# Attention scores rotate over three PSUM banks instead of two, with filler matmuls removed

A Trainium2 kernel in raw Bass, reviewed for correctness before it was run.

## The reference

~~~python
import math
import jax, jax.numpy as jnp
from jax import lax
import numpy as np
D_MODEL = 1024
BATCH = 1
SEQ = 512
DEPTH = 2
MIX_WIDTH = D_MODEL
ATTN_HEAD_DIM = 128
ATTN_HEADS = (MIX_WIDTH // 2) // ATTN_HEAD_DIM
ATTN_WIDTH = ATTN_HEADS * ATTN_HEAD_DIM
IDX_HEADS = 8
IDX_HEAD_DIM = 64
TOPK_MAX = 256
LRU_WIDTH = MIX_WIDTH - ATTN_WIDTH
LRU_BLOCKS = 8
LRU_BLOCK = LRU_WIDTH // LRU_BLOCKS
CONV_WIDTH = 4
LRU_C = 8.0
D_FF = 4 * D_MODEL
ROPE_THETA = 10000.0
Q_BLOCK = 128
LN_EPS = 1e-5
N_MOD = 6
SPLIT_SIZES = (ATTN_WIDTH, ATTN_WIDTH, ATTN_WIDTH,
               IDX_HEADS * IDX_HEAD_DIM, IDX_HEAD_DIM, IDX_HEADS,
               LRU_WIDTH, LRU_WIDTH)
IN_COLS = sum(SPLIT_SIZES)
kernel_name = "hymba_dsa_rglru_deepnorm_adaln"
def _deepnorm_alpha():
    return (2.0 * DEPTH) ** 0.25
def _deepnorm_beta():
    return (8.0 * DEPTH) ** -0.25
def layer_norm(x, g, b):
    xf = x.astype(jnp.float32)
    mu = jnp.mean(xf, -1, keepdims=True)
    var = jnp.mean(jnp.square(xf - mu), -1, keepdims=True)
    y = (xf - mu) * lax.rsqrt(var + LN_EPS) * g.astype(jnp.float32) + b.astype(jnp.float32)
    return y.astype(x.dtype)
def rms_norm(x, g):
    xf = x.astype(jnp.float32)
    y = xf * lax.rsqrt(jnp.mean(jnp.square(xf), -1, keepdims=True) + LN_EPS) * g.astype(jnp.float32)
    return y.astype(x.dtype)
def rope_tables(positions, dim):
    inv = ROPE_THETA ** (-jnp.arange(0, dim, 2, dtype=jnp.float32) / dim)
    ang = positions.astype(jnp.float32)[..., None] * inv
    return jnp.cos(ang)[:, :, None, :], jnp.sin(ang)[:, :, None, :]
def apply_rope(x, cos, sin):
    x1, x2 = jnp.split(x.astype(jnp.float32), 2, axis=-1)
    y = jnp.concatenate([x1 * cos - x2 * sin, x2 * cos + x1 * sin], axis=-1)
    return y.astype(x.dtype)
def dsa_attention(q, k, v, qi, ki, wi):
    B, L = q.shape[0], q.shape[1]
    topk = min(TOPK_MAX, L // 4)
    qb = min(Q_BLOCK, L)
    nblk = L // qb
    def to_blocks(a):
        return a.reshape((B, nblk, qb) + a.shape[2:]).swapaxes(0, 1)
    t_blocks = jnp.arange(L, dtype=jnp.int32).reshape(nblk, qb)
    key_pos = jnp.arange(L, dtype=jnp.int32)
    scale = ATTN_HEAD_DIM ** -0.5
    ki32 = ki.astype(jnp.float32)
    def block(args):
        q_b, qi_b, wi_b, t_b = args
        causal = key_pos[None, :] <= t_b[:, None]
        rel = jax.nn.relu(jnp.einsum('bthd,bsd->bths', qi_b.astype(jnp.float32), ki32))
        idx_score = jnp.einsum('bths,bth->bts', rel, wi_b.astype(jnp.float32))
        idx_score = jnp.where(causal[None], idx_score, -jnp.inf)
        _, sel = lax.top_k(idx_score, topk)
        valid = sel <= t_b[None, :, None]
        k_sel = jax.vmap(lambda kb, ib: kb[ib])(k, sel)
        v_sel = jax.vmap(lambda vb, ib: vb[ib])(v, sel)
        s = jnp.einsum('bthd,btkhd->bhtk', q_b, k_sel).astype(jnp.float32) * scale
        s = jnp.where(valid[:, None], s, -jnp.inf)
        p = jax.nn.softmax(s, axis=-1).astype(v.dtype)
        return jnp.einsum('bhtk,btkhd->bthd', p, v_sel)
    out = lax.map(block, (to_blocks(q), to_blocks(qi), to_blocks(wi), t_blocks))
    return out.swapaxes(0, 1).reshape(B, L, -1)
def causal_depthwise_conv(x, w, b):
    S = x.shape[1]
    xp = jnp.pad(x, ((0, 0), (CONV_WIDTH - 1, 0), (0, 0)))
    y = b
    for j in range(CONV_WIDTH):
        y = y + xp[:, j:j + S] * w[j]
    return y
def _lin_combine(left, right):
    a1, b1 = left
    a2, b2 = right
    return a1 * a2, a2 * b1 + b2
def rg_lru(xc, w_a, b_a, w_x, b_x, lam):
    B, S, _ = xc.shape
    xf = xc.astype(jnp.float32)
    xb = xf.reshape(B, S, LRU_BLOCKS, LRU_BLOCK)
    r = jax.nn.sigmoid(jnp.einsum('bsnc,ncd->bsnd', xb, w_a.astype(jnp.float32)).reshape(B, S, -1)
                       + b_a.astype(jnp.float32))
    i = jax.nn.sigmoid(jnp.einsum('bsnc,ncd->bsnd', xb, w_x.astype(jnp.float32)).reshape(B, S, -1)
                       + b_x.astype(jnp.float32))
    log_a = -LRU_C * r * jax.nn.softplus(-lam.astype(jnp.float32))
    a = jnp.exp(log_a)
    u = jnp.sqrt(-jnp.expm1(2.0 * log_a)) * (i * xf)
    _, h = lax.associative_scan(_lin_combine, (a, u), axis=1)
    return h.astype(xc.dtype)
def setup_inputs(seed: int = 0) -> dict:
    key = jax.random.key(seed)
    ks = jax.random.split(key, 24)
    f32 = jnp.float32
    beta = _deepnorm_beta()
    L = DEPTH
    def nrm(k, shape, std):
        return jax.random.normal(k, shape, f32) * std
    x = jax.random.normal(ks[0], (BATCH, SEQ, D_MODEL), f32)
    c = jax.random.normal(ks[1], (BATCH, D_MODEL), f32)
    positions = jnp.broadcast_to(jnp.arange(SEQ, dtype=jnp.int32)[None, :], (BATCH, SEQ))
    w_mod = nrm(ks[2], (L, D_MODEL, N_MOD * D_MODEL), 0.1 * D_MODEL ** -0.5)
    b_mod = nrm(ks[3], (L, N_MOD * D_MODEL), 0.01)
    col_scale = np.ones((IN_COLS,), np.float32)
    col_scale[2 * ATTN_WIDTH:3 * ATTN_WIDTH] = beta
    w_in = nrm(ks[4], (L, D_MODEL, IN_COLS), D_MODEL ** -0.5) * jnp.asarray(col_scale)
    conv_w = nrm(ks[5], (L, CONV_WIDTH, LRU_WIDTH), CONV_WIDTH ** -0.5)
    conv_b = nrm(ks[6], (L, LRU_WIDTH), 0.01)
    w_gate_a = nrm(ks[7], (L, LRU_BLOCKS, LRU_BLOCK, LRU_BLOCK), LRU_BLOCK ** -0.5)
    b_gate_a = nrm(ks[8], (L, LRU_WIDTH), 0.01)
    w_gate_x = nrm(ks[9], (L, LRU_BLOCKS, LRU_BLOCK, LRU_BLOCK), LRU_BLOCK ** -0.5)
    b_gate_x = nrm(ks[10], (L, LRU_WIDTH), 0.01)
    u = jax.random.uniform(ks[11], (L, LRU_WIDTH), f32, 0.9, 0.999)
    a0 = u ** (1.0 / LRU_C)
    lru_lambda = jnp.log(a0) - jnp.log1p(-a0)
    g_attn_out = 1.0 + nrm(ks[12], (L, ATTN_WIDTH), 0.02)
    g_lru_out = 1.0 + nrm(ks[13], (L, LRU_WIDTH), 0.02)
    w_out = nrm(ks[14], (L, MIX_WIDTH, D_MODEL), MIX_WIDTH ** -0.5 * beta)
    ln1_g = 1.0 + nrm(ks[15], (L, D_MODEL), 0.02)
    ln1_b = nrm(ks[16], (L, D_MODEL), 0.02)
    w_up = nrm(ks[17], (L, D_MODEL, D_FF), D_MODEL ** -0.5)
    w_down = nrm(ks[18], (L, D_FF, D_MODEL), D_FF ** -0.5 * beta)
    ln2_g = 1.0 + nrm(ks[19], (L, D_MODEL), 0.02)
    ln2_b = nrm(ks[20], (L, D_MODEL), 0.02)
    return {"x": x, "c": c, "positions": positions,
            "w_mod": w_mod, "b_mod": b_mod, "w_in": w_in,
            "conv_w": conv_w, "conv_b": conv_b,
            "w_gate_a": w_gate_a, "b_gate_a": b_gate_a,
            "w_gate_x": w_gate_x, "b_gate_x": b_gate_x, "lru_lambda": lru_lambda,
            "g_attn_out": g_attn_out, "g_lru_out": g_lru_out, "w_out": w_out,
            "ln1_g": ln1_g, "ln1_b": ln1_b, "w_up": w_up, "w_down": w_down,
            "ln2_g": ln2_g, "ln2_b": ln2_b}
def reference(x, c, positions, w_mod, b_mod, w_in, conv_w, conv_b, w_gate_a, b_gate_a,
              w_gate_x, b_gate_x, lru_lambda, g_attn_out, g_lru_out, w_out,
              ln1_g, ln1_b, w_up, w_down, ln2_g, ln2_b):
    B, S, _ = x.shape
    alpha = _deepnorm_alpha()
    split_at = [int(v) for v in np.cumsum(SPLIT_SIZES)[:-1]]
    cos_a, sin_a = rope_tables(positions, ATTN_HEAD_DIM)
    cos_i, sin_i = rope_tables(positions, IDX_HEAD_DIM)
    c_act = jax.nn.silu(c)
    for l in range(DEPTH):
        mod = (c_act @ w_mod[l] + b_mod[l])[:, None, :]
        sh1, sc1, g1, sh2, sc2, g2 = jnp.split(mod, N_MOD, axis=-1)
        h = x * (1.0 + sc1) + sh1
        p = h @ w_in[l]
        q, k, v, qi, ki, wi, xr, yg = jnp.split(p, split_at, axis=-1)
        q = apply_rope(q.reshape(B, S, ATTN_HEADS, ATTN_HEAD_DIM), cos_a, sin_a)
        k = apply_rope(k.reshape(B, S, ATTN_HEADS, ATTN_HEAD_DIM), cos_a, sin_a)
        v = v.reshape(B, S, ATTN_HEADS, ATTN_HEAD_DIM)
        qi = apply_rope(qi.reshape(B, S, IDX_HEADS, IDX_HEAD_DIM), cos_i, sin_i)
        ki = apply_rope(ki[:, :, None, :], cos_i, sin_i)[:, :, 0, :]
        wi = wi * (IDX_HEADS ** -0.5)
        attn_out = dsa_attention(q, k, v, qi, ki, wi)
        xc = causal_depthwise_conv(xr, conv_w[l], conv_b[l])
        lru_out = rg_lru(xc, w_gate_a[l], b_gate_a[l], w_gate_x[l], b_gate_x[l], lru_lambda[l])
        lru_out = lru_out * jax.nn.gelu(yg, approximate=True)
        merged = jnp.concatenate([rms_norm(attn_out, g_attn_out[l]),
                                  rms_norm(lru_out, g_lru_out[l])], axis=-1)
        mix = merged @ w_out[l]
        x = layer_norm(alpha * x + (1.0 + g1) * mix, ln1_g[l], ln1_b[l])
        h2 = x * (1.0 + sc2) + sh2
        ff = jnp.square(jax.nn.relu(h2 @ w_up[l])) @ w_down[l]
        x = layer_norm(alpha * x + (1.0 + g2) * ff, ln2_g[l], ln2_b[l])
    return x
_drawn_inputs = setup_inputs
def setup_inputs(seed=0):
    import zlib
    import numpy as np
    out = dict(_drawn_inputs(seed))
    spreads = {}
    factors = {'b_gate_a': 8.0, 'b_gate_x': 8.0, 'g_attn_out': 5.32, 'g_lru_out': 5.283}
    for name, (base, spread) in spreads.items():
        noise = np.random.default_rng([zlib.crc32(name.encode()), seed]).standard_normal(out[name].shape)
        drawn = base * np.exp(spread * noise) if base else spread * noise
        out[name] = __import__('jax').numpy.asarray(drawn.astype(out[name].dtype))
    for name, factor in factors.items():
        out[name] = (out[name] * factor).astype(out[name].dtype)
    return out
~~~

## The kernel before

This version passed the check below.

Parts that the change does not touch are left out, as marked.

~~~python
import numpy as np
import concourse.bass as bass
from concourse import mybir
from contextlib import ExitStack
F32 = mybir.dt.float32
F32R = mybir.dt.float32r
I32 = mybir.dt.int32
ALU = mybir.AluOpType
ACT = mybir.ActivationFunctionType
AX_X = mybir.AxisListType.X
P = 128
DEPTH, D, T, DFF = 2, 1024, 512, 4096
DK = D // P
TT = T // P
HEADS, DH = 4, 128
IDX_HEADS, IDX_DH = 8, 64
TOPK = min(256, T // 4)
AW = HEADS * DH
LW = D - AW
LT = LW // P
CONV = 4
LRU_C = 8.0
LN_EPS = 1e-5
ALPHA = (2.0 * DEPTH) ** 0.25
THETA = 10000.0
SCALE = DH ** -0.5
BIG = 3.0e38
TAKEN = -3.4e38
MASKED = 2.0 ** 100
COL = {}
_at = 0
for _name, _n in (("q", AW), ("k", AW), ("v", AW), ("qi", IDX_HEADS * IDX_DH), ("kiwi", IDX_DH + IDX_HEADS),
                  ("xr", LW), ("yg", LW)):
    COL[_name] = _at
    _at += _n
KIWI = IDX_DH + IDX_HEADS
PRE = ["qi", "xr", "v", "k", "q", "yg", "out0", "out1"]
CHUNK = ["up0", "up1", "down0", "down1"]
NC = DFF // D
PAIRS = 4
GROUPS = len(PRE) + NC * len(CHUNK)
OUT_ORDER = [4, 5, 6, 7, 0, 1, 2, 3]
HALF = DK * 4 // 2
RIGHT_ORDER = [1, 2, 3, 0]
MR = 2
LN_FILL = 14
POOL_LO = ("q", "yg", "out0")
VEC = {}
_at = 0
for _name, _n in (("b_mod", 6 * DK), ("conv_w", CONV * LT), ("conv_b", LT), ("b_gate_a", LT), ("b_gate_x", LT),
                  ("lru_lambda", LT), ("g_attn_out", HEADS), ("g_lru_out", LT), ("ln1_g", DK), ("ln1_b", DK),
                  ("ln2_g", DK), ("ln2_b", DK)):
    VEC[_name] = (_at, _n)
    _at += _n
NV = _at
MODS_NEXT = 2 * DK
MODS_LATE = 4 * DK
NEXT_PAIRS, LATE_PAIRS, MOD_PAIRS = DK, 2 * DK, 3 * DK
FIRST_STAGES = DK // 2
MOD_ROWS = LATE_PAIRS // 2
QUAD = 32
QUADS = P // QUAD
UNITS = [(i, h) for i in range(TT) for h in range(HEADS)]
IDX = [(i, h) for i in range(1, TT) for h in range(IDX_HEADS)]
_pre = {b: [n + str(b) for n in PRE[:6]] for b in range(4)}
for _b in (0, 1):
    _pre[_b] += [f"o{i}" for i in range(TT) if i % 2 == _b]
for _b in (2, 3):
    _pre[_b] += [f"pt{u}" for u in range(len(UNITS)) if u % 2 == _b - 2]
for _b in range(4):
    _pre[_b] += [f"out0{_b}"]
_pre[4] = (["kiwi", "wi"] + [f"vt{m}" for m in range(HEADS)] + [f"gr{m}" for m in range(LT)] +
           ["lms", "lrb", "out10", "sums", "rb"])
_pre[5] = ([f"idx{u}" for u in range(0, len(IDX), 2)] + [f"gi{m}" for m in range(0, LT)] +
           [f"s{u}" for u in range(0, 16, 2)] + ["at0", "at2", "out11", "mb"])
_pre[6] = [f"idx{u}" for u in range(1, len(IDX), 2)] + [f"s{u}" for u in range(1, 16, 2)] + ["at1", "at3", "out12"]
_pre[7] = ["out13"]
_chunk = {b: [f"up0{b}", f"down0{b}"] for b in range(4)}
for _b in range(4):
    _chunk[4 + _b] = [f"up1{_b}", f"down1{_b}"]
_post = {b: [] for b in range(8)}
_post[4], _post[5] = ["sums_b", "rb_b"], ["mb_b"]
def uses_before(b, name, l, c=None):
    per = len(_pre[b]) + NC * len(_chunk[b]) + len(_post[b])
    if c is not None:
        return l * per + c * len(_chunk[b]) + (len(_pre[b]) + _chunk[b].index(name) + 1)
    if name in _post[b]:
        return l * per + (len(_pre[b]) + NC * len(_chunk[b]) + _post[b].index(name) + 1)
    return l * per + (_pre[b].index(name) + 1)
RING = 4
RING_TILES = [f"qi{m}" for m in range(4)] + ["kiwi", "kiwi_swapped"] + [n + str(m) for n in "vkq" for m in range(HEADS)]
def ring_of(name, m=""):
    return RING_TILES.index(f"{name}{m}") % RING
def group_at(name, l, c=None):
    if c is None:
        return l * GROUPS + PRE.index(name)
    return l * GROUPS + c * len(CHUNK) + (len(PRE) + CHUNK.index(name))
def bank_set(name):
    return 4 if name in ("out1", "up1", "down1") else 0
ACC_AT = {1: 0, 2: 2 * P, 3: 5 * P}
def trunk_kernel(nc, A, out):
    ctx = ExitStack()
    with ctx:
        top = [(nc.sbuf_base + 63) // 64 * 64]
        def place(nbytes):
            at = top[0]
            top[0] += (nbytes + 31) // 32 * 32
            assert top[0] <= nc.sbuf_usable_end, (top[0], nc.sbuf_usable_end)
            return at
        def sb(name, shape, dt=F32, at=None):
            n = 4 * int(np.prod(shape[1:]))
            return nc.alloc_sbuf_tensor_at(name, shape, dt, offset=place(n) if at is None else at)
        K2 = 4 * T
# ... lines 114 to 207 left out
        banks = [ctx.enter_context(nc.psum_tensor(f"bank{b}", [P, T], F32)) for b in range(8)]
        def sem(name):
            return ctx.enter_context(nc.semaphore(name))
# ... lines 211 to 352 left out
        def _(pool):
# ... lines 354 to 372 left out
            def layer(l):
# ... lines 374 to 379 left out
                def low_part(name, p):
                    g = group_at(name, l)
                    pool.wait_ge(lo_turn, l * len(POOL_LO) * PAIRS + POOL_LO.index(name) * PAIRS + (p + 1))
                    pool.wait_ge(hi_split, g * PAIRS + (p + 1))
                    pool.wait_ge(lo_split, g * PAIRS + (PAIRS + p))
# ... lines 385 to 401 left out
                def next_loads(c):
                    for n in range(2):
                        pool.wait_ge(mod_used, l * MOD_PAIRS + c * 2 + (NEXT_PAIRS + LATE_PAIRS + n + 1 - MR))
                        pool.dma_start(mod_raw[:, n, :, :], A["w_mod"][l + 1, :, bass.ds(c * T + 2 * n * P, 2 * P)]
                                       .rearrange("(k p) n -> p k n", p=P)).then_inc(mod_in[n], 16)
                def sums(at):
                    for m in range(1, DK - 1):
                        pool.wait_ge(ln_sq_s, at * DK + (m + 1))
# ... lines 410 to 412 left out
                if l < DEPTH - 1:
                    next_loads(0)
                sums(l * 2)
                if l < DEPTH - 1:
                    with pool.Fori(0, NC - 1) as c:
                        next_loads(c + 1)
                sums(l * 2 + 1)
            layers(pool, layer)
            for k, n in enumerate(RIGHT_ORDER):
# ... lines 422 to 425 left out
        def _(pe):
# ... lines 427 to 434 left out
            def turn_vectors():
                pe.wait_ge(p_in_small, 16 * (len(VEC) - 1))
                for l in range(DEPTH):
                    last = turn(banks[0][:, l * P:l * P + NV], stage[0:NV, l, :], ident[0:NV, 0:NV])
                last.then_inc(p_pe, 1)
            def first_strips(s):
# ... lines 441 to 443 left out
                for half in range(2):
                    pe.wait_ge(first_mod_in[2 * s + half], 16)
                    for kk in range(DK):
                        at = kk % QUADS * QUAD
                        last = mm(banks[7][at:at + MOD_ROWS, half * 2 * P:(half + 1) * 2 * P],
                                  csil_w[:, kk, MOD_ROWS - 1:2 * MOD_ROWS - 1], first_mod[2 * s + half][:, kk, :],
                                  start=(half == 0 and kk < QUADS), stop=(half == 1 and kk >= DK - QUADS))
                    last.then_inc(mod_used, 1)
                pe.wait_ge(x_in[s], 16)
# ... lines 453 to 471 left out
            def late_mod(l, n):
# ... lines 473 to 477 left out
                for kk in range(DK):
                    at = kk % QUADS * QUAD
                    o = banks[7][at:at + MOD_ROWS, n % 2 * 2 * P:(n % 2 + 1) * 2 * P]
                    last = mm(o, csil_w[:, kk, MOD_ROWS - 1 - row:2 * MOD_ROWS - 1 - row], mod_raw[:, n % MR, kk, :],
                              start=(n == 0 and kk < QUADS), stop=(n == LATE_PAIRS - 1 and kk >= DK - QUADS))
                last.then_inc(mod_used, 1)
            def group(name, l, hi, lo, ready, c=None, order=range(DK), mods_before=None, spaced=False, between=None):
# ... lines 485 to 494 left out
                for upto, steps in parts:
                    for n, (p, s, m) in enumerate(steps):
# ... lines 497 to 502 left out
                        if m == 0:
                            ready(kk, 2 * p + s)
                        if p == 0 and s == 0:
                            pe.wait_ge(free_s[set_ + m], uses_before(set_ + m, f"{name}{m}", l, c))
                            if m == 3 and mods_before is not None:
                                pe.wait_ge(mods_out, mods_before)
                        wh, wl = (w[:, p, s, m * P:(m + 1) * P] for w in (w_hi, w_lo))
                        o = banks[set_ + m][:, :]
                        first, fin = p == 0 and s == 0, p == PAIRS - 1 and s == 1
                        mm(o, wh, hi(kk), start=first, stop=False)
                        mm(o, wh, lo(kk), start=False, stop=False)
                        last = mm(o, wl, hi(kk), start=False, stop=fin)
                        if fin:
                            last.then_inc(full_s[set_ + m], 1)
                        elif p < PAIRS - 1 and s == 1 and m == 3:
                            last.then_inc(pair_used, 1)
            def a_high(kk):
# ... lines 520 to 540 left out
            def idx_scores(i, l, heads=range(IDX_HEADS)):
                pe.wait_ge(rope_done, l * 13 + 5)
                for h in heads:
                    u = IDX.index((i, h))
                    pe.wait_ge(free_s[5 + u % 2], uses_before(5 + u % 2, f"idx{u}", l))
                for h in heads:
                    u = IDX.index((i, h))
                    b, rows = 5 + u % 2, slice(h % 2 * IDX_DH, (h % 2 + 1) * IDX_DH)
                    mm(banks[b][:, 0:(i + 1) * P], qi[rows, h // 2, i * P:(i + 1) * P],
                       ki[rows, 0:(i + 1) * P], start=True, stop=True).then_inc(full_s[b], 1)
            def spread(b, name, l, src):
# ... lines 552 to 554 left out
                last.then_inc(full_s[b], 1)
            def keep_busy(n, b=6):
                for _ in range(n):
                    mm(banks[b][:, :], ident_r[:, :], ident_r[:, :].unsqueeze(1).broadcast_to([P, TT, P]), start=True, stop=True)
# ... lines 559 to 567 left out
            def last_norm(l, n):
                def add(col, src, first=False, stop=False):
                    for t in range(TT):
                        last = mm(banks[4][:, col + t:col + t + 1], src[:, t * P:(t + 1) * P], ones_d[:, 0:1],
                                  start=first and t == 0, stop=stop and t == TT - 1)
                    return last
                pe.wait_ge(ln_s_s, n)
# ... lines 575 to 591 left out
            def layer_norm(l, tail, n):
                def add(col, src, first=False, stop=False):
                    for t in range(TT):
                        last = mm(banks[4][:, col + t:col + t + 1], src[:, t * P:(t + 1) * P], ones_d[:, 0:1],
                                  start=first and t == 0, stop=stop and t == TT - 1)
                    return last
                pe.wait_ge(ln_q_s, n * (DK - 2) + 2)
                pe.wait_ge(free_s[4], uses_before(4, "sums" + tail, l))
                add(TT, ln_q, first=True)
                pe.wait_ge(free_s[6], uses_before(6, "down12", l, NC - 1) + 1 if tail else uses_before(6, "out12", l) + 1)
                keep_busy(3)
                pe.wait_ge(ln_s_s, n)
                add(0, ln_s)
                pe.wait_ge(ln_sq_s, n * DK)
                add(TT, ln_sq[:, (DK - 1) % 2, :], stop=True).then_inc(full_s[4], 1)
                pe.wait_ge(free_s[5], uses_before(5, "mb" + tail, l))
                mm(banks[5][:, :], ones_d[:, :], ln_s[:, :], start=True, stop=True).then_inc(full_s[5], 1)
                pe.wait_ge(roots_ready, l * 3 + (3 if tail else 2))
                spread(4, "rb" + tail, l, stat[:, 3, :])
                keep_busy(LN_FILL)
            def layer(l):
                def turn_mods():
# ... lines 614 to 648 left out
                        last.then_inc(full_s[4], 1)
                    return run
                def turn_wi():
                    pe.wait_ge(free_s[4], uses_before(4, "kiwi", l) + 1)
                    pe.wait_ge(free_s[4], uses_before(4, "wi", l))
                    for n in range(TT):
                        last = turn(banks[4][:, n * IDX_HEADS:(n + 1) * IDX_HEADS],
                                    ring[64:64 + IDX_HEADS, ring_of("kiwi"), n * P:(n + 1) * P],
                                    ident[64:64 + IDX_HEADS, 64:64 + IDX_HEADS])
                    last.then_inc(full_s[4], 1)
                group("xr", l, a_high, a_low, nothing, between={
                    **dict(zip((20, 23, 26, 29), (idx_pair(1, j) for j in range(IDX_HEADS // 2)))),
                    HALF - 1: turn_wi, HALF: lambda: late_mod(l, 2)})
                late_mod(l, 3)
                group("v", l, a_high, a_low, nothing, between={
                    **{4 * j + 2: idx_pair(2, j) for j in range(IDX_HEADS // 2)},
                    **{HALF + 4 * j + 2: idx_pair(3, j) for j in range(IDX_HEADS // 2)}, HALF: lambda: late_mod(l, 4)})
                late_mod(l, 5)
                group("k", l, a_high, a_low, nothing, between={
                    **dict(zip((2, 6, 11, 15), map(turn_v, range(HEADS)))),
                    HALF + 1: lambda: late_mod(l, 6)})
                late_mod(l, 7)
                def gate_pair(m):
                    def run():
                        pe.wait_ge(gate_in, l * 64 + 64)
                        pe.wait_ge(conv_done, l * LT + (m + 1))
                        for g, (b, name) in enumerate(((4, f"gr{m}"), (5, f"gi{m}"))):
                            pe.wait_ge(free_s[b], uses_before(b, name, l))
                            mm(banks[b][:, :], blk[:, g, m, :], xc[:, m, :], start=True, stop=True).then_inc(full_s[b], 1)
                    return run
                group("q", l, a_high, a_low, nothing, between={
                    **{6 + 6 * m: gate_pair(m) for m in range(LT)}, HALF: lambda: late_mod(l, 8)})
                late_mod(l, 9)
                group("yg", l, a_high, a_low, nothing, between={HALF: lambda: late_mod(l, 10)})
                late_mod(l, 11)
                def scores(u):
                    i, h = UNITS[u]
                    b = 5 + u % 2
                    pe.wait_ge(free_s[b], uses_before(b, f"s{u}", l))
                    o = banks[b][:, 0:(i + 1) * P]
                    mm(o, q[:, h, i * P:(i + 1) * P], k[:, h, 0:(i + 1) * P], start=True, stop=False)
                    pe.wait_ge(mask_ready, l * TT + (i + 1))
                    mm(o, ident_r[:, :], mask_of(i), start=False, stop=True).then_inc(full_s[b], 1)
                def turned(u):
                    i, h = UNITS[u]
                    b = 2 + u % 2
                    pe.wait_ge(free_s[5 + u % 2], uses_before(5 + u % 2, f"s{u}", l) + 1)
                    pe.wait_ge(free_s[b], uses_before(b, f"pt{u}", l))
                    for j in range(i + 1):
                        last = turn(banks[b][:, j * P:(j + 1) * P], probs[:, u % 3, j * P:(j + 1) * P], ident[:, :])
                    last.then_inc(full_s[b], 1)
                def values(u):
                    i, h = UNITS[u]
                    b = i % 2
                    pe.wait_ge(free_s[2 + u % 2], uses_before(2 + u % 2, f"pt{u}", l) + 1)
                    if h == 0:
                        pe.wait_ge(free_s[b], uses_before(b, f"o{i}", l))
                    for j in range(i + 1):
                        last = mm(banks[b][:, h * DH:(h + 1) * DH], probs_t[:, u % 2, j * P:(j + 1) * P],
                                  v[:, j, h * DH:(h + 1) * DH], start=(j == 0), stop=(j == i))
                    last.then_inc(full_s[b] if h == HEADS - 1 else pv_done, 1)
                def lru_sums():
                    pe.wait_ge(sq_added, l * (LT - 1) + (LT - 1))
                    pe.wait_ge(free_s[4], uses_before(4, "lms", l))
                    for t in range(TT):
                        last = mm(banks[4][:, t:t + 1], sq_l[:, 0, t * P:(t + 1) * P], ones_d[:, 0:1], start=True, stop=True)
                    last.then_inc(full_s[4], 1)
                late_mod(l, 12)
                pe.wait_ge(rope_done, l * 13 + 13)
                pe.wait_ge(free_s[4], uses_before(4, "lms", l))
                scores(0)
                scores(1)
                for u in range(len(UNITS)):
                    if u == 6:
                        late_mod(l, 13)
                    if u + 2 < len(UNITS):
                        scores(u + 2)
                    if u == 15:
                        lru_sums()
                    if u < 8:
                        keep_busy(2, 4)
                    turned(u)
                    if u >= 1:
                        values(u - 1)
                values(len(UNITS) - 1)
                def turn_tile(i):
                    def run():
                        b = 5 + i % 2
                        pe.wait_ge(root_diag_s, l * TT + (i + 1))
                        pe.wait_ge(free_s[b], uses_before(b, f"at{i}", l))
                        for h in range(HEADS):
                            last = mm(banks[b][:, h * P:(h + 1) * P], an[:, i, h * DH:(h + 1) * DH], root_diag[:, i % 2, :],
                                      start=True, stop=True)
                        last.then_inc(full_s[b], 1)
                    return run
                late_mod(l, 14)
                turn_tile(0)()
                turn_tile(1)()
                pe.wait_ge(roots_ready, l * 3 + 1)
                spread(4, "lrb", l, mix_root[:, 0:TT])
                late_mod(l, 15)
                group("out0", l, mix_hi, mix_lo, mix_ready(l * (5 * DK)), order=OUT_ORDER, between={10: turn_tile(2), 12: turn_tile(3)})
                turn_mods()
                group("out1", l, mix_hi, mix_lo, nothing, order=OUT_ORDER, mods_before=l * (NC + 1) + 2, spaced=True)
                layer_norm(l, "", l * 2 + 1)
                def chunk(l, c, last):
                    group("up0", l, a_high, a_low, a_ready(l * 2 * DK + DK), c)
                    group("up1", l, a_high, a_low, nothing, c)
                    group("down0", l, b_high, b_low, b_ready(l * (5 * DK) + DK + c * DK), c)
                    if l < DEPTH - 1:
                        pe.wait_ge(free_s[7], uses_before(7, "down13", l, c))
                        for n in range(2):
                            summed_pair(2 * n, mod_raw[:, n, :, :],
                                        l * NEXT_PAIRS + c * 2 + (n + 1))
                    group("down1", l, b_high, b_low, nothing, c, spaced=last, between={HALF: turn_left} if last and l == DEPTH - 1 else None,
                          mods_before=l * (NC + 1) + c + 3 if l < DEPTH - 1 else None)
                chunks(pe, l, chunk)
                if l < DEPTH - 1:
# ... lines 767 to 771 left out
        def _(act):
# ... lines 773 to 858 left out
            def layer(l):
# ... lines 860 to 919 left out
                def idx_relu(i, heads=range(IDX_HEADS)):
                    if (i, heads[0]) == IDX[0]:
                        act.wait_ge(a_lo_s, l * 2 * DK + (DK + 2))
                    for h in heads:
                        u = IDX.index((i, h))
                        b = 5 + u % 2
                        act.wait_ge(full_s[b], uses_before(b, f"idx{u}", l) + 1)
                        act.wait_ge(idx_acc, l * len(IDX) + (u + 1))
                        af(rel[:, u % 2, 0:(i + 1) * P], banks[b][:, 0:(i + 1) * P], ACT.Relu).then_inc(free_s[b], 1)
                split_hi("v", l, 0)
# ... lines 930 to 954 left out
                idx_relu(3, range(4, 8))
                v_out_first()
                split_hi("k", l, PAIRS - 1)
                for p in range(PAIRS):
                    for m in ((0, 1), (2,), (3,), ())[p]:
                        vt_out(m)
                    if p < PAIRS - 1:
                        split_hi("q", l, p)
                def k_out():
                    for m in range(HEADS):
                        rope_tile("k", k[:, m, :], m)
                k_out()
                split_hi("q", l, PAIRS - 1)
                def q_out():
                    for m in range(HEADS):
                        rope_tile("q", q[:, m, :], m, SCALE)
                def gate_out(m):
                    for b, name, dst, bias in ((4, "gr", th, "b_gate_a"), (5, "gi", gi, "b_gate_x")):
                        act.wait_ge(full_s[b], uses_before(b, f"{name}{m}", l) + 1)
                        af(dst[:, m, :], banks[b][:, :], ACT.Sigmoid, bias=vcol(bias, m)).then_inc(free_s[b], 1)
                split_hi("yg", l, 0)
                gate_out(0)
                gate_out(1)
                split_hi("yg", l, 1)
                gate_out(2)
                gate_out(3)
                split_hi("yg", l, 2)
                q_out()
                split_hi("yg", l, PAIRS - 1)
                slot(l, "out0", yg_out)
                def decay(m):
                    act.wait_ge(free_s[4], uses_before(4, f"gr{m}", l) + 1)
                    af(lru_a[:, m, :], th[:, m, :], ACT.Exp, scale=neg_sp[:, m:m + 1]).then_inc(decay_done, 1)
                    act.wait_ge(decay_done, l * LT + (m + 1))
                    af(th[:, m, :], th[:, m, :], ACT.Tanh, scale=vcol("lru_lambda", m)).then_inc(lru_exp, 1)
                def expo(u):
                    i, h = UNITS[u]
                    b, n = 5 + u % 2, (i + 1) * P
                    act.wait_ge(attn_max, l * 16 + (u + 1))
                    if u >= 3:
                        b3 = 2 + (u - 3) % 2
                        act.wait_ge(full_s[b3], uses_before(b3, f"pt{u - 3}", l) + 1)
                    af(probs[:, u % 3, 0:n], banks[b][:, 0:n], ACT.Exp, bias=negm[:, u:u + 1],
                       accum_out=rsum[:, u:u + 1]).then_inc(free_s[b], 1)
                def probs_turned(u):
                    i, h = UNITS[u]
                    b = 2 + u % 2
                    act.wait_ge(full_s[b], uses_before(b, f"pt{u}", l) + 1)
                    if u >= 2:
                        i2, h2 = UNITS[u - 2]
                        if h2 == HEADS - 1:
                            act.wait_ge(full_s[i2 % 2], uses_before(i2 % 2, f"o{i2}", l) + 1)
                        else:
                            act.wait_ge(pv_done, l * 12 + (3 * i2 + h2 + 1))
                    n = (i + 1) * P
                    af(probs_t[:, u % 2, 0:n], banks[b][:, 0:n], ACT.Copy).then_inc(free_s[b], 1)
                def attn_squares(i):
                    b = i % 2
                    act.wait_ge(free_s[b], uses_before(b, f"o{i}", l) + 1)
                    af(ring[:, i, :], an[:, i, :], ACT.Square, accum_out=attn_ss[:, i:i + 1]).then_inc(attn_sq, 1)
                def mix_roots(n, lo, hi):
                    act.wait_ge(var_done, n)
                    af(mix_var[:, lo:hi], mix_var[:, lo:hi], ACT.Sqrt).then_inc(root_done, 1)
                for u in range(len(UNITS)):
                    expo(u)
                    if u >= 1:
                        probs_turned(u - 1)
                    if u < LT:
                        decay(u)
                    if u == 5:
                        for m in range(LT):
                            act.wait_ge(lru_m, l * LT + (m + 1))
                            af(th[:, m, :], th[:, m, :], ACT.Sqrt).then_inc(lru_sqrt, 1)
                    if u in (7, 11, 15):
                        attn_squares(u // HEADS - 1)
                    if 9 <= u < 9 + LT:
                        m = u - 9
                        act.wait_ge(lru_out, l * LT + (m + 1))
                        af(sq_l[:, m, :], xc[:, m, :], ACT.Square).then_inc(sq_ready, 1)
                probs_turned(len(UNITS) - 1)
                mix_roots(l * 4 + 1, 0, 2 * TT - 1)
                attn_squares(TT - 1)
# ... lines 1037 to 1109 left out
        def _(ve):
# ... lines 1111 to 1165 left out
            def fold_gains(blk, shift, scale, g, b):
                G, B, RG, RB = (gains[:, 4 * blk + n, :] for n in range(4))
# ... lines 1168 to 1210 left out
            def split_lo(name, l, p, c=None):
                g = group_at(name, l, c)
                if name == "out1" and p == 0:
                    ve.wait_ge(lo_split, g * PAIRS + PAIRS)
                ve.wait_ge(hi_split, g * PAIRS + (p + 1))
# ... lines 1216 to 1260 left out
            def ln_stats(l, tail, n):
                ve.wait_ge(full_s[4], uses_before(4, "sums" + tail, l) + 1)
                v_.tensor_copy(stat[:, 0:2, :].rearrange("p a t -> p (a t)"), banks[4][:, 0:2 * TT]).then_inc(free_s[4], 1)
                ve.wait_ge(free_s[4], uses_before(4, "sums" + tail, l) + 1)
                step(tt(stat[:, 2, :], stat[:, 0, :], stat[:, 0, :], ALU.mult))
                step.settle()
# ... lines 1267 to 1270 left out
                v_.reciprocal(stat[:, 3, :], stat[:, 2, :]).then_inc(roots_ready, 1)
                ve.wait_ge(full_s[5], uses_before(5, "mb" + tail, l) + 1)
                center(0)
                center(1)
                ve.wait_ge(full_s[4], uses_before(4, "rb" + tail, l) + 1)
            def residual(l, name, m, gate, c=None):
                b = bank_set(name) + m % 4
# ... lines 1278 to 1280 left out
            def ln_sum(l, name, m, c=None):
# ... lines 1282 to 1285 left out
                else:
                    step.settle()
                    ins = tt(ln_s[:, :], ln_s[:, :], x[:, m, :], ALU.add)
                    if m == (DK - 2 if name == "down1" and l == DEPTH - 1 else DK - 1):
                        ins.then_inc(ln_s_s, 1)
                    else:
# ... lines 1292 to 1300 left out
            def layer(l):
# ... lines 1302 to 1342 left out
                def idx_add(i, heads):
                    if (i, heads[0]) == IDX[0]:
                        ve.wait_ge(free_s[4], uses_before(4, "wi", l) + 1)
                    for h in heads:
                        u = IDX.index((i, h))
                        b = 5 + u % 2
                        n = (i + 1) * P
                        ve.wait_ge(free_s[b], uses_before(b, f"idx{u}", l) + 1)
                        if h:
                            ve.wait_ge(idx_acc, l * len(IDX) + (2 + u))
                        stt(acc_of(i), rel[:, u % 2, 0:n], wi[:, i, h:h + 1],
                            acc_of(i) if h else causal[:, (TT - 1 - i) * P:TT * P], ALU.mult, ALU.add).then_inc(idx_acc, 1)
                rounds = [0]
                per = TOPK // 8
                def topk(upto):
                    for r in range(rounds[0], upto):
                        i = 1 + r // per
                        if r % per == 0:
                            ve.wait_ge(idx_acc, l * len(IDX) + (2 + i * IDX_HEADS))
                            ve.sem_inc(dve_step, 1)
                            step.n += 1
# ... lines 1364 to 1415 left out
                masks()
                split_lo("k", l, 3)
                for p, rounds_ in enumerate((13, 17, 21, 25)):
                    ve.sem_inc(lo_turn, 1)
                    topk(rounds_)
                def lru_gated(m):
                    ve.wait_ge(free_s[5], uses_before(5, f"gi{m}", l) + 1)
                    ve.wait_ge(conv_done, l * LT + (m + 1))
                    step(tt(xc[:, m, :], xc[:, m, :], gi[:, m, :], ALU.mult))
                def lru_input(m):
                    ve.wait_ge(lru_exp, l * LT + (m + 1))
                    ve.wait_ge(lru_squared, l * LT + (m + 1))
                    stt(th[:, m, :], lru_a2[:, m, :], 1.0, th[:, m, :], ALU.add, ALU.mult).then_inc(lru_m, 1)
                def lru_scan(m):
                    ve.wait_ge(lru_sqrt, l * LT + (m + 1))
                    step(tt(th[:, m, :], th[:, m, :], xc[:, m, :], ALU.mult))
                    step.settle()
                    step(v_.tensor_tensor_scan(gi[:, m, :], lru_a[:, m, :], th[:, m, :], 0.0, ALU.mult, ALU.add))
                    step.settle()
                    tt(xc[:, m, :], gi[:, m, :], yg[:, m, :], ALU.mult).then_inc(lru_out, 1)
                def k_out():
                    for m in range(HEADS):
                        rope("k", m, k[:, m, :], cos_m, sin_m)
                def q_out():
                    for m in range(HEADS):
                        rope("q", m, q[:, m, :], cos_m, sin_m)
                topk(26)
                k_out()
                for p, rounds_ in enumerate((29, 32, 34, 36)):
                    ve.sem_inc(lo_turn, 1)
                    topk(rounds_)
                q_out()
                for p, rounds_ in enumerate((39, 42, 45, 47)):
                    ve.sem_inc(lo_turn, 1)
                    topk(rounds_)
                def row_max(u):
                    i, h = UNITS[u]
                    b = 5 + u % 2
                    ve.wait_ge(full_s[b], uses_before(b, f"s{u}", l) + 1)
                    v_.reduce_max(negm[:, u:u + 1], banks[b][:, 0:(i + 1) * P], AX_X, negate=True).then_inc(attn_max, 1)
                def attn_tile(i):
                    b, us = i % 2, slice(i * HEADS, (i + 1) * HEADS)
                    for u in (i * HEADS + 2, i * HEADS + 3):
                        ve.wait_ge(free_s[5 + u % 2], uses_before(5 + u % 2, f"s{u}", l) + 1)
                    step(v_.reciprocal(rinv[:, us], rsum[:, us]))
                    ve.wait_ge(full_s[b], uses_before(b, f"o{i}", l) + 1)
                    step.settle()
                    tt(by_head(an[:, i, :]), by_head(banks[b][:, :]), rinv[:, us].unsqueeze(2).broadcast_to([P, HEADS, DH]),
                       ALU.mult).then_inc(free_s[b], 1)
                for u in range(len(UNITS)):
                    row_max(u)
                    topk(3 * per)
                    if u < 2:
                        lru_gated(2 * u)
                        lru_gated(2 * u + 1)
                    if 1 <= u < 1 + LT:
                        lru_input(u - 1)
                    elif 6 <= u < 6 + LT:
                        lru_scan(u - 6)
                    if 11 <= u < 11 + LT - 1:
                        m = u - 10
                        ve.wait_ge(sq_ready, l * LT + (m + 1))
                        if m > 1:
                            ve.wait_ge(sq_added, l * (LT - 1) + (m - 1))
                        tt(sq_l[:, 0, :], sq_l[:, 0, :], sq_l[:, m, :], ALU.add).then_inc(sq_added, 1)
                    if u in (6, 10, 14):
                        attn_tile((u - 6) // HEADS)
                def mix_vars(n):
                    if n == 1:
                        ve.wait_ge(full_s[4], uses_before(4, "lms", l) + 1)
                        step(ts(mix_var[:, 0:TT], banks[4][:, 0:TT], D / LW, LN_EPS, ALU.mult, ALU.add))
                        ve.wait_ge(attn_sq, l * TT + (TT - 1))
                        step(ts(mix_var[:, TT:2 * TT - 1], attn_ss[:, 0:TT - 1], 1.0 / AW, LN_EPS, ALU.mult, ALU.add))
                        step.settle()
                        ve.sem_inc(free_s[4], 1)
                        ve.sem_inc(var_done, 1)
                    else:
                        ve.wait_ge(attn_sq, l * TT + TT)
                        ts(mix_var[:, 2 * TT - 1:2 * TT], attn_ss[:, TT - 1:TT], 1.0 / AW, LN_EPS,
                           ALU.mult, ALU.add).then_inc(var_done, 1)
                def mix_recips(n, lo, hi):
# ... lines 1497 to 1503 left out
                def lru_merge(m):
                    ve.wait_ge(full_s[4], uses_before(4, "lrb", l) + 1)
                    stt(xc[:, m, :], xc[:, m, :], vcol("g_lru_out", m), banks[4][:, :], ALU.mult, ALU.mult).then_inc(m_full, 1)
                def lru_low(m):
# ... lines 1508 to 1572 left out
                def chunk(l, c, last):
# ... lines 1574 to 1590 left out
                    def down_out(j):
                        def run():
                            for m in range(4 * j, 4 * j + 4):
                                residual(l, f"down{j}", m, 5, c)
                                if last and (m < DK - 1 or l < DEPTH - 1):
                                    ln_sum(l, f"down{j}", m, c)
                        return run
# ... lines 1598 to 1663 left out
ROUND = 1.5 * 2.0 ** 23
TWO_PI = (6.28125, 0.001934051513671875, 2 * np.pi - 6.28125 - 0.001934051513671875)
PI_IN = 3.1415925
INS = ["x", "c", "positions", "w_mod", "b_mod", "w_in", "conv_w", "conv_b", "w_gate_a", "b_gate_a", "w_gate_x",
# ... lines 1668 to 1675 left out
def kernel(**inputs):
# ... lines 1677 to 1680 left out
    for name, a in [(n, inputs[n]) for n in INS] + [("freq", rope_frequencies())]:
        a = np.ascontiguousarray(a)
        arrays[f"in_{name}_dram"] = a
        args[name] = nc.dram_tensor(f"in_{name}_dram", a.shape, mybir.dt.from_np(a.dtype), kind="ExternalInput").ap()
    out = nc.dram_tensor("out_dram", (1, T, D), F32, kind="ExternalOutput").ap()
# ... lines 1686 to 1689 left out
~~~

## The change

The change gives the attention score tiles a third PSUM bank, so that PE can run one unit further ahead of the row maxima on VectorE and the exponentials on ScalarE. `SCORE_BANKS` and `score_bank(u)` replace every `5 + u % 2` of the score path, and the use lists `_pre[4]`, `_pre[5]` and `_pre[6]` are redealt so that the semaphore counts follow. Three units are primed before the loop. The `keep_busy(2, 4)` filler on bank 4 goes, since that bank now holds scores.

~~~diff
--- before.py
+++ after.py
@@ -60,8 +60,11 @@
 MOD_ROWS = LATE_PAIRS // 2
 QUAD = 32
 QUADS = P // QUAD
 UNITS = [(i, h) for i in range(TT) for h in range(HEADS)]
+SCORE_BANKS = (5, 6, 4)
+def score_bank(u):
+    return SCORE_BANKS[u % len(SCORE_BANKS)]
 IDX = [(i, h) for i in range(1, TT) for h in range(IDX_HEADS)]
 _pre = {b: [n + str(b) for n in PRE[:6]] for b in range(4)}
 for _b in (0, 1):
     _pre[_b] += [f"o{i}" for i in range(TT) if i % 2 == _b]
@@ -69,12 +72,12 @@
     _pre[_b] += [f"pt{u}" for u in range(len(UNITS)) if u % 2 == _b - 2]
 for _b in range(4):
     _pre[_b] += [f"out0{_b}"]
 _pre[4] = (["kiwi", "wi"] + [f"vt{m}" for m in range(HEADS)] + [f"gr{m}" for m in range(LT)] +
-           ["lms", "lrb", "out10", "sums", "rb"])
+           [f"s{u}" for u in range(2, 16, 3)] + ["lms", "lrb", "out10", "sums", "rb"])
 _pre[5] = ([f"idx{u}" for u in range(0, len(IDX), 2)] + [f"gi{m}" for m in range(0, LT)] +
-           [f"s{u}" for u in range(0, 16, 2)] + ["at0", "at2", "out11", "mb"])
-_pre[6] = [f"idx{u}" for u in range(1, len(IDX), 2)] + [f"s{u}" for u in range(1, 16, 2)] + ["at1", "at3", "out12"]
+           [f"s{u}" for u in range(0, 16, 3)] + ["at0", "at2", "out11", "mb"])
+_pre[6] = [f"idx{u}" for u in range(1, len(IDX), 2)] + [f"s{u}" for u in range(1, 16, 3)] + ["at1", "at3", "out12"]
 _pre[7] = ["out13"]
 _chunk = {b: [f"up0{b}", f"down0{b}"] for b in range(4)}
 for _b in range(4):
     _chunk[4 + _b] = [f"up1{_b}", f"down1{_b}"]
@@ -682,18 +685,18 @@
                 group("yg", l, a_high, a_low, nothing, between={HALF: lambda: late_mod(l, 10)})
                 late_mod(l, 11)
                 def scores(u):
                     i, h = UNITS[u]
-                    b = 5 + u % 2
+                    b = score_bank(u)
                     pe.wait_ge(free_s[b], uses_before(b, f"s{u}", l))
                     o = banks[b][:, 0:(i + 1) * P]
                     mm(o, q[:, h, i * P:(i + 1) * P], k[:, h, 0:(i + 1) * P], start=True, stop=False)
                     pe.wait_ge(mask_ready, l * TT + (i + 1))
                     mm(o, ident_r[:, :], mask_of(i), start=False, stop=True).then_inc(full_s[b], 1)
                 def turned(u):
                     i, h = UNITS[u]
                     b = 2 + u % 2
-                    pe.wait_ge(free_s[5 + u % 2], uses_before(5 + u % 2, f"s{u}", l) + 1)
+                    pe.wait_ge(free_s[score_bank(u)], uses_before(score_bank(u), f"s{u}", l) + 1)
                     pe.wait_ge(free_s[b], uses_before(b, f"pt{u}", l))
                     for j in range(i + 1):
                         last = turn(banks[b][:, j * P:(j + 1) * P], probs[:, u % 3, j * P:(j + 1) * P], ident[:, :])
                     last.then_inc(full_s[b], 1)
@@ -715,19 +718,17 @@
                     last.then_inc(full_s[4], 1)
                 late_mod(l, 12)
                 pe.wait_ge(rope_done, l * 13 + 13)
                 pe.wait_ge(free_s[4], uses_before(4, "lms", l))
-                scores(0)
-                scores(1)
+                for u in range(len(SCORE_BANKS)):
+                    scores(u)
                 for u in range(len(UNITS)):
                     if u == 6:
                         late_mod(l, 13)
-                    if u + 2 < len(UNITS):
+                    if u >= 1 and u + 2 < len(UNITS):
                         scores(u + 2)
                     if u == 15:
                         lru_sums()
-                    if u < 8:
-                        keep_busy(2, 4)
                     turned(u)
                     if u >= 1:
                         values(u - 1)
                 values(len(UNITS) - 1)
@@ -988,9 +989,9 @@
                     act.wait_ge(decay_done, l * LT + (m + 1))
                     af(th[:, m, :], th[:, m, :], ACT.Tanh, scale=vcol("lru_lambda", m)).then_inc(lru_exp, 1)
                 def expo(u):
                     i, h = UNITS[u]
-                    b, n = 5 + u % 2, (i + 1) * P
+                    b, n = score_bank(u), (i + 1) * P
                     act.wait_ge(attn_max, l * 16 + (u + 1))
                     if u >= 3:
                         b3 = 2 + (u - 3) % 2
                         act.wait_ge(full_s[b3], uses_before(b3, f"pt{u - 3}", l) + 1)
@@ -1449,15 +1450,15 @@
                     ve.sem_inc(lo_turn, 1)
                     topk(rounds_)
                 def row_max(u):
                     i, h = UNITS[u]
-                    b = 5 + u % 2
+                    b = score_bank(u)
                     ve.wait_ge(full_s[b], uses_before(b, f"s{u}", l) + 1)
                     v_.reduce_max(negm[:, u:u + 1], banks[b][:, 0:(i + 1) * P], AX_X, negate=True).then_inc(attn_max, 1)
                 def attn_tile(i):
                     b, us = i % 2, slice(i * HEADS, (i + 1) * HEADS)
                     for u in (i * HEADS + 2, i * HEADS + 3):
-                        ve.wait_ge(free_s[5 + u % 2], uses_before(5 + u % 2, f"s{u}", l) + 1)
+                        ve.wait_ge(free_s[score_bank(u)], uses_before(score_bank(u), f"s{u}", l) + 1)
                     step(v_.reciprocal(rinv[:, us], rsum[:, us]))
                     ve.wait_ge(full_s[b], uses_before(b, f"o{i}", l) + 1)
                     step.settle()
                     tt(by_head(an[:, i, :]), by_head(banks[b][:, :]), rinv[:, us].unsqueeze(2).broadcast_to([P, HEADS, DH]),
~~~

## The check

The check is the build for the chip, then a run in the instruction-level simulator with its race detector on. The run must end, and the outputs must be finite and agree with the reference within bounds. The ways it can end:

A. it passes
B. a data race: two accesses to the same memory (SBUF, PSUM or DRAM) that nothing orders, a PSUM bank conflict among them
C. a semaphore race: a wait that different increments can meet, or an increment or clear that is not ordered with a wait and can change what the wait sees
D. deadlock or hang: instructions wait on each other for ever, whether the build finds the cycle, the simulator stops, or the run times out
E. NaN or inf turns up in an output or on the way
F. wrong values: finite, but they differ from the reference by more than the check allows
G. a read of memory that was never written or still holds another tile's data, or an access out of bounds
H. the build refuses the kernel: no space, an operand or instruction that the hardware rules do not allow, or a check of the builder such as low-precision accumulation
I. the chip stops the program with an error

## The review, before the run

**Use lists.** Bank 5 takes s0, 3, 6, 9, 12, 15, bank 6 takes s1, 4, 7, 10, 13, and bank 4 takes s2, 5, 8, 11, 14. Each list matches `score_bank(u)` in order, and `uses_before` derives `per` from the list lengths, so later names shift consistently. Each score use has one full increment (the mask matmul in `scores`) and one free increment (`expo`).

**Bank 4 guard before the first score: least trusted place.** PE still runs these lines:

`pe.wait_ge(rope_done, l * 13 + 13)`
`pe.wait_ge(free_s[4], uses_before(4, "lms", l))`
then `scores(0)`, `scores(1)`, `scores(2)`.

The second wait used to protect the filler matmuls on bank 4. It meant "everything up to gr3 has been freed". `"lms"` was then at index 10 of `_pre[4]` (kiwi, wi, four vt, four gr), so at l = 0 the wait asked for 11.

The list now has s2, s5, s8, s11 and s14 in front of `"lms"`. Its index is 15, so the unchanged text asks for 16.

At that point `free_s[4]` can only have the base count of one plus ten frees, which is 11. The five missing increments come from `expo(2)`, `expo(5)`, `expo(8)`, `expo(11)` and `expo(14)` on ScalarE.

- `expo(u)` waits on `attn_max`.
- `attn_max` comes from `row_max(u)`, which waits on `full_s[score_bank(u)]`.
- That increment comes from `scores(u)`, which PE issues only after the blocked wait.

ScalarE stops at `expo(0)`, which comes first in its loop. VectorE stops at `row_max(0)`, waiting for `full_s[5]`.

No other visible increment fills the gap. The frees of lms, lrb, out10, sums and rb all follow PE work that lies after the wait. The previous version passed with the exact count, so there are no five spare increments. The cycle closes in the first layer. The Trainium skill's "Debugging Trainium Hangs" names an unsatisfiable set of semaphore waits as a typical kernel hang, and this is one.

The guard is not needed for bank 4 any more. `scores(2)` has its own `pe.wait_ge(free_s[b], uses_before(b, f"s{u}", l))`, which asks for 11 at l = 0.

**Rest of the rotation, supposing PE got through.**
- Prefetch: the loop issues scores 3 to 15 for u = 1 to 13, once each. `scores(3)` needs s0 freed by `expo(0)`, which needs nothing later from PE.
- `lru_sums` at u = 15 waits for s14 to be freed. `expo(14)` needs only row_max 14 and pt11, both issued earlier. Here the `"lms"` count of 16 is right.
- `decay(m)` waits for `gr{m}` by name. Those indices lie in front of the new entries and do not move.
- `probs` still has three slots, guarded in `expo` by the transpose of u - 3.
- `attn_tile(i)` names units 4i+2 and 4i+3, which now cover two of three banks. Unit 4i+1 is on the third. For i = 0, `row_max(6)` follows s6, and PE issues `scores(6)` after `turned(1)` has waited for s1. The same holds for i = 1 and 2. Tile 3 would rest on ScalarE program order or on the lms wait, a secondary concern that is not reached.
- Removing `keep_busy(2, 4)` removes the only other writer of bank 4 in this phase apart from `lru_sums`.
- Shapes, dtypes and numerics are unchanged: a score tile uses at most 512 fp32 columns, one bank.

**Earlier code.** Everything that runs before the blocked wait in layer 0 keeps its counts, so nothing earlier has a new reason to fail.

Chances: A 2%, B 2%, C 1%, D 93%, E 0.5%, F 0.5%, G 0.5%, H 0.5%, I 0%.

Forecast: D

## The result

The version deadlocked.

~~~text
DeadlockException: Deadlock detected!
simulate(): machine quiescent with 25 timeline(s) still parked — deadlock:
  core 0 I-2190: parked on SemWait { wait: SyncWait { sync_type: semaphore, id: 112, ant_name: Some("bank_free4"), wait_mode: sem_ge_imm, wait_value: Some(16), wait_reg: None }, receive_overhead_ns: 12 }
  core 0 I-251: parked on SemWait { wait: SyncWait { sync_type: semaphore, id: 124, ant_name: Some("lo_split"), wait_mode: sem_ge_imm, wait_value: Some(32), wait_reg: None }, receive_overhead_ns: 0 }
  core 0 I-6550: parked on DeviceAcquire { device: Engine { engine: Activation, component: WAIT_STAGE }, role: OTHER, parts: DeviceParts { mask: 65535, mode: 0 } }
  core 0 I-6550: parked on SemWait { wait: SyncWait { sync_type: semaphore, id: 159, ant_name: Some("attn_max"), wait_mode: sem_ge_imm, wait_value: Some(1), wait_reg: None }, receive_overhead_ns: 8 }
  core 0 I-6552: parked on DeviceAcquire { device: Engine { engine: Activation, component: WAIT_STAGE }, role: OTHER, parts: DeviceParts { mask: 65535, mode: 0 } }
  core 0 I-6554: parked on DeviceAcquire { device: Engine { engine: Activation, component: WAIT_STAGE }, role: OTHER, parts: DeviceParts { mask: 65535, mode: 0 } }
  core 0 I-6556: parked on DeviceAcquire { device: Engine { engine: Activation, component: WAIT_STAGE }, role: OTHER, parts: DeviceParts { mask: 65535, mode: 0 } }
  core 0 I-6558: parked on DeviceAcquire { device: Engine { engine: Activation, component: WAIT_STAGE }, role: OTHER, parts: DeviceParts { mask: 65535, mode: 0 } }
  core 0 I-6560: parked on DeviceAcquire { device: Engine { engine: Activation, component: WAIT_STAGE }, role: OTHER, parts: DeviceParts { mask: 65535, mode: 0 } }
  core 0 I-6562: parked on DeviceAcquire { device: Engine { engine: Activation, component: WAIT_STAGE }, role: OTHER, parts: DeviceParts { mask: 65535, mode: 0 } }
  core 0 I-6564: parked on DeviceAcquire { device: Engine { engine: Activation, component: WAIT_STAGE }, role: OTHER, parts: DeviceParts { mask: 65535, mode: 0 } }
  core 0 I-6568: parked on DeviceAcquire { device: Engine { engine: Activation, component: ISSUE_QUEUE }, role: OTHER, parts: DeviceParts { mask: 65535, mode: 0 } }
  core 0 I-8527: parked on SemWait { wait: SyncWait { sync_type: semaphore, id: 105, ant_name: Some("bank_full5"), wait_mode: sem_ge_imm, wait_value: Some(18), wait_reg: None }, receive_overhead_ns: 7 }
  core 0 I-8529: parked on DeviceAcquire { device: Engine { engine: DVE, component: WAIT_STAGE }, role: OTHER, parts: DeviceParts { mask: 65535, mode: 0 } }
[cut]
~~~

## The repair

A later version passed the same check. Against the failing version:

~~~diff
--- before.py
+++ after.py
@@ -712,19 +712,18 @@
                     last.then_inc(full_s[b] if h == HEADS - 1 else pv_done, 1)
                 def lru_sums():
                     pe.wait_ge(sq_added, l * (LT - 1) + (LT - 1))
                     pe.wait_ge(free_s[4], uses_before(4, "lms", l))
                     for t in range(TT):
                         last = mm(banks[4][:, t:t + 1], sq_l[:, 0, t * P:(t + 1) * P], ones_d[:, 0:1], start=True, stop=True)
                     last.then_inc(full_s[4], 1)
                 late_mod(l, 12)
                 pe.wait_ge(rope_done, l * 13 + 13)
-                pe.wait_ge(free_s[4], uses_before(4, "lms", l))
                 for u in range(len(SCORE_BANKS)):
                     scores(u)
                 for u in range(len(UNITS)):
                     if u == 6:
                         late_mod(l, 13)
                     if u >= 1 and u + 2 < len(UNITS):
                         scores(u + 2)
                     if u == 15:
                         lru_sums()
~~~

## Why

**The fault** is one wait on PE that the change does not edit but whose value it raises. In `layer`, after `late_mod(l, 12)`, PE runs these in code order:

1. `pe.wait_ge(rope_done, l * 13 + 13)`
2. `pe.wait_ge(free_s[4], uses_before(4, "lms", l))`
3. the priming loop with `scores(0)`, `scores(1)` and `scores(2)`.

`uses_before` returns the position of the name in `_pre[4]` plus one, plus a layer offset. Before the change, kiwi, wi, four `vt` and four `gr` stood in front of `"lms"`, so the wait asked for 11 in layer 0. It then meant that bank 4 was free after `gr3`. That protected `keep_busy(2, 4)`, which wrote bank 4 inside the loop.

The change inserts `[f"s{u}" for u in range(2, 16, 3)]`, which is s2, s5, s8, s11 and s14, in front of `"lms"`. The same text now asks for 10 + 5 + 1 = 16. The tool prints this number: `bank_free4` with `wait_value: Some(16)`.

**Who waits for whom.** The five extra increments come from `expo` for units 2, 5, 8, 11 and 14, through `.then_inc(free_s[b], 1)`.

- On ScalarE, `expo(0)` comes first in the unit loop and waits for `attn_max`. The tool shows `attn_max` with value 1, which is `l * 16 + (u + 1)` for l = 0 and u = 0.
- On VectorE, `row_max(0)` gives that increment and waits for `full_s[5]`. In `_pre[5]`, twelve `idx` and four `gi` stand in front of s0, so it asks for 16 + 1 + 1 = 18. The tool shows `bank_full5` with 18.
- On PE, `scores(0)` gives that increment, and it stands after the wait for 16.

So PE waits for ScalarE, ScalarE for VectorE, and VectorE for PE. All three values belong to layer 0. Apart from the one for I-6550, which is itself a blocked head, the `DeviceAcquire` lines for Activation and DVE show instructions queued behind the two blocked heads.

**The repair** deletes exactly this wait. The other printed lines of that diff are context. It is a cure and does not merely quiet the check. The order that bank 4 needs before its first score is stated in `scores` by `pe.wait_ge(free_s[b], uses_before(b, f"s{u}", l))`, which for s2 in layer 0 asks for 11, the old value. The place where the `"lms"` count does belong keeps it: `lru_sums` waits for 16 at u = 15, before it overwrites bank 4. The repaired version passed the same check.

**Not settled.** The output is cut and prints no current semaphore values. That `free_s[4]` stood at 11 is inferred from the use list and from the earlier version having passed a wait for 11. The parked wait on `lo_split` for 32 belongs to a line that cannot be identified from the printed code. It is most simply a consequence of the stall, since deleting one PE wait was enough.

## On a chip

Yes, it would hang there too: the three engines would wait on semaphores that nothing can raise, whatever the timing. This rests on the code's counts and on the Trainium skill's "Debugging Trainium Hangs", which lists unsatisfiable semaphore waits as a cause of hangs and describes how a run then ends in a timeout. A chip run is not run.

## The review in hindsight

The review was right. The deciding step was to evaluate an unedited line against the edited list: "Its index is 15, so the unchanged text asks for 16." It then asked who supplies the five missing increments and found them all behind `scores(0)`. The tool's 16 on `bank_free4` matches its figure, and the parked waits on `attn_max` and `bank_full5` match its path. The review gave no numbers for the ScalarE and VectorE waits, which the tool shows as 1 and 18.

It also called the guard no longer needed, because `scores(2)` carries its own wait. The repair deletes the guard, and that version passed.

Its remaining worry, that `attn_tile(3)` does not name unit 13 on the third bank, raised no failure: the repair leaves those lines alone and the version passed with the race detector on.

## What to carry to other kernels

When wait values are computed from positions in a list, inserting entries changes the waits on every name behind the insertion, including lines the diff does not show as edited. Where the list length is also the stride per layer, as `per` is here, it shifts the waits on all names of that list in later layers too. After such a change, find every use of each name so affected and recompute its value. Then check whether any increment it now counts comes from work, on any engine, that depends on something the waiting engine issues after that wait. When the code that a guard protected is removed, check whether the guard should go with it.
